# A change to a kernel

A Trainium2 kernel in Tile. Each change is traced through the code before it is run; then its result is given, and at the end why.

## The inputs

From the reference program:

~~~python
D_MODEL = 1024
BATCH = 1
SEQ = 256
DEPTH = 1
CONV_WIDTH = 512
CONV_K = 31
HGRN_HEADS = 4
HGRN_DK = 128
HGRN_DV = 128
HGRN_KW = HGRN_HEADS * HGRN_DK
HGRN_VW = HGRN_HEADS * HGRN_DV
CHUNK = 64
MEM_LEN = 256
XA_HEADS = 4
XA_HEAD_DIM = D_MODEL // XA_HEADS
N_GROUPS = 4
EXPERTS_PER_GROUP = 8
N_EXPERTS = N_GROUPS * EXPERTS_PER_GROUP
TOP_K = 2
D_FF = 512
EPS = 1e-6
ROUTER_BIAS_SCALE = 0.01
_COLS = (CONV_WIDTH, CONV_WIDTH, HGRN_KW, HGRN_KW, HGRN_VW, HGRN_VW, D_MODEL, D_MODEL)
IN_COLS = sum(_COLS)
SPLITS = [sum(_COLS[:i]) for i in range(1, len(_COLS))]
DEPTH_2 = 2
GRID_W = 64
CTX_LEN = 256
HEAD_DIM = 64
NA_HEADS = D_MODEL // 2 // HEAD_DIM
NA_WIN_ROWS = 8
NA_WIN_COLS = 16
DIFF_HEAD_DIM = 64
DIFF_V_DIM = 2 * DIFF_HEAD_DIM
DIFF_HEADS = D_MODEL // 2 // DIFF_V_DIM
NA_WIDTH = NA_HEADS * HEAD_DIM
DIFF_QK_WIDTH = DIFF_HEADS * 2 * DIFF_HEAD_DIM
DIFF_V_WIDTH = DIFF_HEADS * DIFF_V_DIM
ATTN_OUT_WIDTH = NA_WIDTH + DIFF_V_WIDTH
CONV_WIDTH_2 = 3
def setup_inputs(seed=0):
    out = dict(first_inputs(seed))
    for name, value in second_inputs(seed + 1).items():
        if name != "x":
            out[name + "_2"] = value
    return out
def setup_inputs(seed=0):
    import zlib
    import numpy as np
    out = dict(_drawn_inputs(seed))
    spreads = {}
    factors = {'norm_mix_g': 2.85,
     'conv_ln_b': 13.709,
     'hgrn_onorm_g': 5.743,
     'norm_xa_g': 8.0,
     'norm_mem_g': 3.864,
     'router_group_b': 64.0,
     'router_expert_b': 21.376,
     'na_rpb_2': 4.899,
     'conv_b': 8.0,
     'conv_ln_g': 8.0,
     'norm_ffn_g': 8.0}
    for name, (base, spread) in spreads.items():
        noise = np.random.default_rng([zlib.crc32(name.encode()), seed]).standard_normal(out[name].shape)
        drawn = base * np.exp(spread * noise) if base else spread * noise
        out[name] = jnp.asarray(drawn.astype(out[name].dtype))
    for name, factor in factors.items():
        out[name] = (out[name] * factor).astype(out[name].dtype)
    return out
~~~

## The kernel

This version passes the check below. Parts that the changes do not touch are left out, as marked.

~~~python
from contextlib import ExitStack, contextmanager, nullcontext
from functools import partial
from itertools import chain, cycle, islice
import numpy as np
import concourse.bass as bass
import concourse.tile as tile
from concourse import mybir
from concourse.bass import ds
F32 = mybir.dt.float32
F32R = mybir.dt.float32r
I32 = mybir.dt.int32
U8 = mybir.dt.uint8
# ... lines 13 to 17 left out
T = 256
D = 1024
KO = 8
EPS = 1e-6
CAP = 64
NE = 32
# ... lines 24 to 40 left out
_COLS = {}
_o = 0
for _n, _k in [
    ("norm_mix_g", 8), ("conv_b", 4), ("conv_ln_g", 4), ("conv_ln_b", 4), ("conv_w", 124),
    ("hgrn_onorm_g", 1), ("norm_xa_g", 8), ("norm_mem_g", 8), ("norm_ffn_g", 8),
    ("final_norm_g", 8), ("mod_b_2", 144), ("norm_g_2", 48),
    ("diff_subln_g_2", 1), ("conv_w_2", 24), ("final_g_2", 8),
]:
    _COLS[_n] = (_o, _k)
    _o += _k
NCOLS = _o
# ... lines 52 to 64 left out
def _constants():
    p = np.arange(128)
    def fill(table, n, **parts):
# ... lines 68 to 72 left out
    same = (p[:, None] // 64) == (p[None, :] // 64)
    row, colm = p[:, None], p[None, :]
    main = fill(
# ... lines 76 to 88 left out
    hgrn = fill(_CHGRN, NCHGRN, tri=same & (row <= colm), sfx=same & (row > colm), **lev)
# ... lines 90 to 99 left out
    rope = fill(_CROPE, NCROPE, perm=perm, cos=np.cos(ang).T[i], sin=np.sin(ang).T[i])
    return main, hgrn, rope, np.ascontiguousarray(masks.transpose(1, 0, 2)).reshape(128, -1)
def lay(inp):
# ... lines 103 to 110 left out
    a["cols"] = np.concatenate([_cols(np.ascontiguousarray(vec[n])) for n in _COLS], axis=1)
# ... lines 112 to 126 left out
    for n in ("gate", "up", "down"):
# ... lines 128 to 134 left out
    for n in ("gate", "up"):
# ... lines 136 to 147 left out
    st = np.clip(cc - 8, 0, 48)
# ... lines 149 to 154 left out
def kl(t, n=None):
    return [t[:, k] for k in range(n or t.shape[1])]
def two(ps):
    return ps.rearrange("p (a t) -> p a t", a=2)
class Stream:
    def __init__(self, prog, pieces, whole=False):
        self.p, self.pieces, self.raw, self.parts, self.whole = prog, pieces, {}, {}, whole
        self.nl = self.ns = 0
    def load(self, i):
        p = self.p
        while self.nl <= min(i, len(self.pieces) - 1):
            src = self.pieces[self.nl]
            raw = p.wtile("whole" if self.whole else "raw")
            p.nc.sync.dma_start(raw[:, : src.shape[-1]], src)
            self.raw[self.nl] = raw
            self.nl += 1
    def split(self, i):
        p = self.p
        while self.ns <= min(i, len(self.pieces) - 1):
            self.load(self.ns)
            n = self.pieces[self.ns].shape[-1]
            raw, hi, lo = self.raw.pop(self.ns)[:, :n], p.wtile("hi")[:, :n], p.wtile("lo")[:, :n]
            p.nc.scalar.copy(hi, raw)
            p.nc.vector.tensor_tensor(lo, raw, hi.bitcast(F32), op=ALU.subtract)
            self.parts[self.ns] = (hi, lo)
            self.ns += 1
    def get(self, i):
        if self.whole:
            self.load(i)
            return self.raw.pop(i), None
        self.split(i)
        return self.parts.pop(i)
class Prog:
    def __init__(self, ctx, tc, A, out, dbg=None):
        self.tc, self.nc, self.A, self.out, self.dbgs = tc, tc.nc, A, out, dbg or {}
        self.ctx = ctx
        self.cp = ctx.enter_context(tc.tile_pool(name="cp", bufs=1))
# ... lines 192 to 197 stand in the diff
    @contextmanager
    def behind(self, level, fill=False):
        cur, was = self.tc.cur_priority, self.fill
        self.tc.cur_priority, self.fill = cur + int(level * 1000000), fill or level >= 1 or self.fill
        yield
        self.tc.cur_priority, self.fill = cur, was
    @contextmanager
    def front(self):
        cur, self.tc.cur_priority = self.tc.cur_priority, 1
        yield
        self.tc.cur_priority = cur
    def tag(self, tag):
        return "f" + tag if self.fill else tag
    def wtile(self, part):
        pool, tag, bufs = (self.bp, "f" + part, FBUFS) if self.fill else (self.wp, "w" + part, self.bufs)
        if part == "whole":
            tag, bufs = ("f" + next(self.turns), {part: 1}) if self.fill else ("wraw", {part: self.bufs["raw"]})
        return pool.tile([128, 1024], F32R if part in ("hi", "lo") else F32, name=tag, tag=tag, bufs=bufs[part])
    def dbg(self, name, ap):
        if name in self.dbgs:
            self.nc.sync.dma_start(self.dbgs[name], ap)
    def ps(self, name="ps"):
        if self.fill:
            return self.pp.tile([128, 512], F32, name=name, tag="fps", bufs=1)
        return self.pp.tile([128, 512], F32, name=name, tag="ps", bufs=3)
    def cps(self, name="cps"):
        return self.pp.tile([128, 512], F32, name=name, tag="cps", bufs=4)
    def col(self, name, i=0):
        o, _ = _COLS[name]
        return self.cols[:, o + i : o + i + 1]
    def con(self, name):
        o, k = _CONST[name]
        return self.const[:, o : o + k]
    def stream(self, w, items, whole=False):
        pieces, where = [], []
        for o, n in items:
            if pieces and pieces[-1][1] == o and o + n - pieces[-1][0] <= 1024:
                pieces[-1] = (pieces[-1][0], o + n)
            else:
                pieces.append((o, o + n))
            where.append((len(pieces) - 1, o - pieces[-1][0]))
        st = Stream(self, [w[:, a:b] for a, b in pieces], whole)
        last = -1
        for (i, o), (_, n) in zip(where, items):
            if i != last:
                hi, lo = st.get(i)
                last = i
            yield hi[:, o : o + n], None if whole else lo[:, o : o + n]
    def split(self, hi, lo, src):
        self.nc.scalar.copy(hi, src)
        self.nc.vector.tensor_tensor(lo, src, hi.bitcast(F32), op=ALU.subtract)
    def mm3(self, ps, wh, wl, xh, xl, start, stop, **k):
        mm = self.nc.tensor.matmul
        if wl is None:
            mm(ps, wh, xh, start=start, stop=stop, **k)
            return
# ... lines 254 to 261 stand in the diff
        nc.scalar.copy(zh[:, :, T : T + 1], sh)
        nc.vector.tensor_tensor(zh[:, :, T + 1 : T + 2], sh, zh[:, :, T : T + 1].bitcast(F32), op=ALU.subtract)
        def add(k):
            nc.scalar.activation(zh[:, k, 0:T], x[k], AF.Copy, scale=g(k))
            nc.vector.scalar_tensor_tensor(zl[:, k], x[k], g(k), zh[:, k, 0:T].bitcast(F32), op0=ALU.mult, op1=ALU.subtract)
        return add, zh, zl
    def lin_ahead(self, st, z, ev):
        _, zh, zl = z
        nc, mm = self.nc, self.nc.tensor.matmul
        got = [next(st) for _ in range(2)]
        banks = [self.cps() for _ in range(2)]
        for ks in (range(KO - 2), range(KO - 2, KO)):
            for (hi, lo), ps in zip(got, banks):
                for k in ks:
                    s = slice(k * 128, (k + 1) * 128)
                    mm(ps[:, 0 : T + 2], hi[:, s], zh[:, k], start=(k == 0), stop=False, skip_group_check=True)
                    mm(ps[:, 0:T], hi[:, s], zl[:, k], start=False, stop=False, skip_group_check=True)
                    mm(ps[:, 0 : T + 2], lo[:, s], zh[:, k], start=False, stop=(k == KO - 1), skip_group_check=True)
        t = self.sp.tile([128, 2 * T], F32, name="za", tag="sg", bufs=3)
        b = self.xp.tile([128, 2], F32, name="zb", tag="zb")
        for j, ps in enumerate(banks):
            v = t[:, j * T : (j + 1) * T]
            nc.vector.tensor_tensor(v, ps[:, 0:T], self.rs, op=ALU.mult)
            nc.vector.tensor_reduce(b[:, j : j + 1], ps[:, T : T + 2], axis=AX.X, op=ALU.add)
            nc.scalar.activation(v, v, AF.Identity, bias=b[:, j : j + 1])
        ev(2, t)
    def lin_steps(self, w, nts, ktot, xh, xl, n, evac, k0=0, z=None, nz=2):
        ko = len(xh)
        per = 512 // n
        st = self.stream(w, [((t * ktot + k0 + k) * 128, min(8, ko - k) * 128) for t in nts for k in range(0, ko, 8)], xl is None)
        for i in range(len(nts)):
            if z and i < nz:
                if i % 2 == 0:
                    self.lin_ahead(st, z, partial(evac, i))
                yield
                continue
            if i % per == 0:
                bank = self.ps()
            ps = bank[:, (i % per) * n : (i % per + 1) * n]
            for k in range(0, ko, 8):
                hi, lo = next(st)
# ... lines 303 to 312 left out
            if i % per == per - 1:
                with self.front() if self.fill else nullcontext():
                    evac(i - per + 1, per, bank)
            yield
    def lin(self, *a, **k):
        for _ in self.lin_steps(*a, **k):
            self.tick()
    def tick(self):
        if self.bg is not None:
            self.bg -= 1
            if self.bg <= 0:
                with self.behind(0, fill=True):
                    if next(self.csteps, 0) == 0:
                        self.bg = None
        if self.pace and not self.fill:
            self.credit += self.pace
            while self.credit >= 1 and self.blocks < 144:
                self.credit -= 1
                self.mods_to((self.blocks + 1) / 4)
    def rows(self, w, blocks, ko, nb=512, whole=False):
        st = self.stream(w, [((b * ko + k) * nb, nb) for b in blocks for k in range(ko)], whole)
        for b in blocks:
            for k in range(ko):
                yield (b, k, *next(st))
    def tok_steps(self, w, blocks, nb, xh, xl, evac):
        for b, k, hi, lo in self.rows(w, blocks, KO, nb, xl is None):
# ... lines 339 to 341 left out
            if k == 0:
                banks = [self.ps() for _ in range(nt * nb // 512)]
# ... lines 344 to 351 left out
            if k == KO - 1:
                with self.front() if self.fill else nullcontext():
                    evac(b, banks)
            if k % 4 == 3:
                yield
    def lin_tok(self, *a):
        for _ in self.tok_steps(*a):
            pass
    def lin_blk(self, w, blocks, xh, xl, evac):
        ko = len(xh)
        for b, k, hi, lo in self.rows(w, blocks, ko, whole=xl is None):
            if k == 0:
                tiles = [self.cps() for _ in range(4)]
# ... lines 365 to 369 left out
    def stats(self, mean, count, bank=None, early=True):
        bank = bank or self.ps
        st = {"ps": bank("pms"), "i": 0}
        nc = self.nc
        def add(src, s=None):
            n = (src if s is None else s).shape[-1]
            i, st["i"], st["n"] = st["i"], st["i"] + 1, n
            if s is None:
                s = self.sp.tile([128, n], F32, name="sq", tag=self.tag("sq" if n == T else "sg"),
                                 bufs=1 if self.fill else 2 if n == T else 3)
# ... lines 380 to 400 left out
    def spread(self, cols, bank):
        r = bank("prs")
        for t in range(cols.shape[-1]):
            self.nc.tensor.matmul(
                r[:, t * 128 : (t + 1) * 128], cols[:, t : t + 1].broadcast_to([128, 128]), self.con("ident"),
# ... lines 406 to 409 left out
        add, end = self.stats(mean, len(srcs), bank, False)
# ... lines 411 to 413 left out
    def xpart(self, tag):
        return self.xp.tile([128, 2 * KO * (T + 1)], F32R, name=tag, tag=tag)
    def parts(self, tag):
        t = self.xpart(tag)[:, 0 : 2 * KO * T].rearrange("p (a k t) -> p a k t", a=2, k=KO)
        return t[:, 0], t[:, 1]
    def norm(self, x, g, xh=None, xl=None, keep=None, shift=None, st=None, rs=False):
# ... lines 420 to 424 left out
        for k in range(KO):
            y = keep[k] if keep else self.sp.tile([128, T], F32, name="ny", tag=self.tag("ny"), bufs=1 if self.fill else 2)
            nc.vector.scalar_tensor_tensor(y, x[k], g(k), r, op0=ALU.mult, op1=ALU.mult)
            if keep:
                if shift:
                    nc.scalar.activation(y, y, AF.Identity, bias=shift(k))
                continue
            if shift is None:
                self.split(xh[k], xl[k], y)
            else:
                nc.scalar.activation(xh[k], y, AF.Identity, bias=shift(k))
                nc.vector.scalar_tensor_tensor(
                    xl[k], y, shift(k), xh[k].bitcast(F32), op0=ALU.add, op1=ALU.subtract
                )
    def setup(self):
        nc = self.nc
        self.x = self.cp.tile([128, KO, T], F32, name="x")
        xv = self.A["xT"].rearrange("p (k t) -> p k t", k=KO)
        self.const = self.cp.tile([128, NCONST], F32, name="const")
# ... lines 444 to 446 left out
        self.cols = self.cp.tile([128, NCOLS], F32, name="cols")
        nc.sync.dma_start(self.cols, self.A["cols"])
        self.xk = kl(self.x)
        self.modt = [
            (self.cp.tile([128, 72], F32, name=f"mo{i}"), self.cp.tile([128, 40], F32, name=f"mc{i}") if i == 0 else None)
            for i in range(2)
        ]
    def mixer(self):
        nc, tc, A, sp = self.nc, self.tc, self.A, self.sp
        stt, tt_, mm = nc.vector.scalar_tensor_tensor, nc.vector.tensor_tensor, nc.tensor.matmul
        ident = self.con("ident")
        with ExitStack() as st:
# ... lines 459 to 464 left out
            self.norm(self.xk, lambda k: self.col("norm_mix_g", k), xh, xl, st=self.first_stats(half)[1])
# ... lines 466 to 472 left out
            with self.behind(0.0001):
                nc.sync.dma_start(lbt, A["lb"])
            lb, omlb = l0, l1
            with self.behind(0.0004):
# ... lines 477 to 583 left out
            o, _ = _COLS["conv_w"]
            def conv(cs):
                for c in cs:
                    for j in range(31):
                        wj = self.cols[:, o + c * 31 + j : o + c * 31 + j + 1]
# ... lines 589 to 592 left out
            with self.behind(0.002):
# ... lines 594 to 599 left out
            for hp in range(2):
# ... lines 601 to 614 left out
                nc.scalar.activation(y, ps, AF.Copy, scale=self.col("hgrn_onorm_g"))
# ... lines 616 to 639 left out
            for c in range(4):
                tt_(cu[:, c], r, cu[:, c], op=ALU.mult)
                nc.scalar.activation(
                    cu[:, c], cu[:, c], AF.Silu, bias=self.col("conv_ln_b", c), scale=self.col("conv_ln_g", c)
# ... lines 644 to 653 left out
            self.lin(A["w_mix_out"], range(8), KO, kl(mhl[:, 0]), kl(mhl[:, 1]), T, self.ev_add(self.x_stats()))
            self.dbg("x1", self.x)
    def first_stats(self, half):
        add, end = self.stats("m1024", 2, early=False)
# ... lines 658 to 669 left out
    def unscaled(self, gain, tiles):
        zh, zl = (kl(a) + kl(b) for a, b in (tiles[0:2], tiles[2:4]))
        nc = self.nc
        def add(k):
            nc.scalar.activation(zh[k], self.xk[k], AF.Copy, scale=self.col(gain, k))
            nc.vector.scalar_tensor_tensor(
                zl[k], self.xk[k], self.col(gain, k), zh[k].bitcast(F32), op0=ALU.mult, op1=ALU.subtract
# ... lines 677 to 679 left out
        self.st = self.stats("m1024", KO)
# ... lines 681 to 686 left out
        st = self.stats("m1024", KO, early=False)
# ... lines 688 to 691 left out
    def ev_add(self, sums):
        def ev(nt, cnt, ps):
            self.nc.vector.tensor_tensor(self.x[:, nt : nt + 2], two(ps), self.x[:, nt : nt + 2], op=ALU.add)
            for k in range(nt, nt + 2):
                sums(k)
        return ev
    def memory(self):
# ... lines 699 to 701 left out
        mh = self.cyp.tile([128, 2, KO, T], F32, name="mh", tag="cy")
        mh, self.sqs = kl(mh[:, 0]), mh[:, 1]
        yield
        self.norm(kl(mem), lambda k: self.col("norm_mem_g", k), keep=mh, st=self.whole_stats(mem, self.sqs)[1])
        yield
# ... lines 707 to 713 left out
        yield
    def cross(self):
        nc, tc, A, sp = self.nc, self.tc, self.A, self.sp
        stt = nc.vector.scalar_tensor_tensor
        with ExitStack() as st:
            mp = st.enter_context(tc.tile_pool(name="xa", bufs=1, reuse_waits="tile"))
# ... lines 720 to 722 left out
            o_, _ = _COLS["norm_ffn_g"]
            nc.vector.tensor_tensor(
                rw, rw, self.cols[:, o_ : o_ + KO, None].broadcast_to([128, KO, 36]), op=ALU.mult
# ... lines 726 to 735 left out
            def first(h):
# ... lines 737 to 747 left out
                for i in range(2):
                    nc.scalar.activation(
                        p[:, i], ps[:, i * T : (i + 1) * T], AF.Exp, bias=m[:, i : i + 1], scale=rq[:, i : i + 1],
# ... lines 751 to 775 left out
            for h in range(4):
                for _ in islice(st_q, 2):
# ... lines 778 to 781 left out
            def ahead(k):
                s = sp.tile([128, T], F32, name="sq", tag="sq", bufs=2)
                nc.scalar.activation(s, self.x[:, k], AF.Square)
                for tt in range(2):
                    ts = slice(tt * 128, (tt + 1) * 128)
                    for o, n, a, b in ((tt * 36, 36, self.x[:, k, ts], rw[:, k]), (72 + tt, 1, s[:, ts], self.con("m1024"))):
                        nc.tensor.matmul(
                            self.lg[:, o : o + n], a, b, start=(k == 0 and o == 0), stop=(k == KO - 1), skip_group_check=True
                        )
                nc.scalar.activation(xg[k], self.x[:, k], AF.Copy, scale=self.col("norm_ffn_g", k))
                if k == 5:
                    w = sp.tile([128, 1], F32, name="warm", tag="warm", bufs=2)
                    nc.scalar.activation(w, s[:, 0:1], AF.Sqrt)
            self.lin(A["xa_o"], range(8), KO, kl(oh), kl(ol), T, self.ev_add(ahead))
            self.dbg("x2", self.x)
    def moe(self):
        nc, tc, A, sp = self.nc, self.tc, self.A, self.sp
        tt_, stt, mm = nc.vector.tensor_tensor, nc.vector.scalar_tensor_tensor, nc.tensor.matmul
        ident = self.con("ident")
        with ExitStack() as st:
# ... lines 802 to 815 left out
            for tt in range(2):
                for k4 in range(2):
# ... lines 818 to 823 left out
                    nc.scalar.activation(th[:, tt, s], ps, AF.Copy, scale=sd[:, tt : tt + 1])
# ... lines 825 to 889 left out
            for e in range(NE + 1):
                order += [(e, "gate"), (e, "up")] if e < NE else []
# ... lines 892 to 899 left out
            with tc.If(cnt > CAP), self.behind(1):
# ... lines 901 to 907 left out
                fh = [a for _ in range(4) for a in kl(two(xt("fh")))]
# ... lines 909 to 919 left out
                with tc.For_i(0, NE, 1) as e:
# ... lines 921 to 923 left out
                    gh = [a for _ in range(2) for a in kl(two(xt("gh")))]
# ... lines 925 to 932 left out
                    def dyn(n):
                        return A[n][ds(e, 1)].rearrange("o p n -> (o p) n")
                    self.lin_blk(dyn("moe_gate"), range(1), fh, None, ev_g)
                    self.lin_blk(dyn("moe_up"), range(1), fh, None, ev_u)
                    self.lin_blk(dyn("moe_down"), range(2), gh, None, ev_d)
            iw = [mp.tile([128, 2, 129], F32, name=f"iw{i}") for i in range(2)]
            for t in iw:
                for tt in range(2):
                    nc.scalar.copy(t[:, tt, 0:128], ident)
            y = [self.cps("y") for _ in range(4)]
            iota = self.con("iota")[:, None, :].broadcast_to([128, 2, 64])
            def gather(g):
                P = mp.tile([128, 2, 4, 128], F32R, name="P", tag="P")
                for j in range(4):
                    for tt in range(2):
                        nc.vector.tensor_scalar(
                            P[:, tt, j].rearrange("p (l s) -> p l s", l=2), iota, val[:, tt, 4 * g + j : 4 * g + j + 1],
                            None, ALU.is_equal,
                        )
                X = []
                PX[g] = P, X
                for k in range(KO):
                    ps = self.ps("pg")
                    for i, t in enumerate((th, tl)):
                        for tt in range(2):
                            mm(ps[:, i * 256 : (i + 1) * 256], t[:, tt, k * 128 : (k + 1) * 128], P[:, tt, :, 0:64],
                               start=(tt == 0), stop=(tt == 1))
                    X.append(xt("X", F32R))
                    nc.scalar.copy(
                        X[k].rearrange("p (e l s) -> p l e s", e=4, l=2), ps.rearrange("p (l e s) -> p l e s", l=2, e=4)
                    )
                    yield
            PX, todo = {}, {}
            def beside(e):
                with self.behind(0, fill=True):
                    if e < E_0:
                        return
                    self.credit += R_MOE / 4
                    while self.credit >= 1:
                        self.credit -= 1
                        next(self.csteps, None)
            def up(e):
                g, j = e // 4, e % 4
                P, X = PX[g]
                for tt in range(2):
                    nc.vector.tensor_copy(iw[e % 2][:, tt, 128:129], cw[:, tt, e : e + 1])
                ps = self.ps("pt")
                for tt in range(2):
                    mm(ps[:, tt * 129 : tt * 129 + 129], P[:, tt, j].bitcast(F32), iw[e % 2][:, tt], start=True, stop=True)
                PT = mp.tile([128, T], F32R, name="PT", tag="PT", bufs=2)
                pt3 = ps[:, 0:258].rearrange("p (a t) -> p a t", a=2)
                nc.scalar.copy(two(PT), pt3[:, :, 0:128])
                ws = sp.tile([128, 1], F32, name="ws", tag="ws", bufs=3)
                nc.vector.tensor_reduce(ws, pt3[:, :, 128:129].rearrange("p a t -> p t a"), axis=AX.X, op=ALU.add)
                ahead = gather(g + 1) if j == 3 and g < NE // 4 - 1 else iter(())
                gu = []
                for i in range(2):
                    ps = self.ps("pgu")
                    for k in range(KO):
                        if k % 2 == 0:
                            parts = S.get(at[e, ("gate", "up")[i]] + k // 2)
                        for n, w in enumerate(parts):
                            mm(ps, X[k][:, j * 128 : (j + 1) * 128], w[:, k % 2 * 512 : k % 2 * 512 + 512], start=(k == 0 and n == 0),
                               stop=(k == KO - 1 and n == 1))
                        if k % 2:
                            next(ahead, None)
                    s = mp.tile([128, 512], F32, name=f"s{i}", tag=f"s{i}")
                    nc.scalar.copy(s, ps)
                    gu.append(s)
                    beside(e)
                todo[e] = gu, PT, ws
            def hidden(e):
                gu, PT, ws = todo[e]
                ps = self.ps("pf")
                for i in range(2):
                    for f in range(4):
                        mm(ps[:, i * 256 + f * 64 : i * 256 + f * 64 + 64], gu[i][:, f * 128 : (f + 1) * 128],
                           self.con("fold"), start=True, stop=True)
                hid = mp.tile([128, 4, 64], F32, name="hid", tag="hid", bufs=2)
                nc.scalar.activation(hid, ps[:, 0:256].rearrange("p (f s) -> p f s", f=4), AF.Silu)
                tt_(hid, ps[:, 256:512].rearrange("p (f s) -> p f s", f=4), hid, op=ALU.mult)
# ... lines 1014 to 1016 left out
            def down(e):
                H, PT, ws = todo.pop(e)
                for c in range(2):
                    ps = self.ps("pd")
                    for f in range(4):
                        if f % 2 == 0:
                            parts = S.get(at[e, "down"] + c * 2 + f // 2)
                        for n, w in enumerate(parts):
                            mm(ps, H[:, f], w[:, f % 2 * 512 : f % 2 * 512 + 512], start=(f == 0 and n == 0),
                               stop=(f == 3 and n == 1))
                    oh = mp.tile([128, 512], F32R, name="oh", tag="oh", bufs=2)
                    ol = mp.tile([128, 512], F32R, name="ol", tag="ol", bufs=2)
                    nc.scalar.activation(oh, ps, AF.Copy, scale=ws)
                    stt(ol, ps, ws, oh.bitcast(F32), op0=ALU.mult, op1=ALU.subtract)
                    for d4 in range(4):
                        d = 4 * c + d4
                        o = y[d // 2][:, (d % 2) * T : (d % 2) * T + T]
                        w = slice(d4 * 128, (d4 + 1) * 128)
                        mm(o, oh[:, w], PT, start=(e == 0 and d % 2 == 0), stop=False, skip_group_check=True)
                        mm(o, ol[:, w], PT, start=False, stop=(e == NE - 1), skip_group_check=True)
                    beside(e)
            for _ in gather(0):
                pass
            for e in range(NE):
                up(e)
                if e:
                    down(e - 1)
                hidden(e)
            down(NE - 1)
            ps = self.ps("pms")
            w2 = mp.tile([128, KO, 2], F32, name="w2")
            o_, _ = _COLS["final_norm_g"]
            g = self.cols[:, o_ : o_ + KO]
            nc.vector.tensor_copy(w2[:, :, 0:1], self.con("m1024")[:, None, :].broadcast_to([128, KO, 1]))
            stt(w2[:, :, 1], g, self.con("m1024"), g, op0=ALU.mult, op1=ALU.mult)
            def sums(k):
                s = sp.tile([128, T], F32, name="sq", tag="sq", bufs=2)
                nc.scalar.activation(s, self.x[:, k], AF.Square)
                for tt in range(2):
                    mm(ps[:, 2 * tt : 2 * tt + 2], s[:, tt * 128 : (tt + 1) * 128], w2[:, k],
                       start=(k == 0 and tt == 0), stop=(k == KO - 1), skip_group_check=True)
# ... lines 1058 to 1064 stand in the diff
            a, b = (ps[:, 0:4].rearrange("p (t i) -> p i t", i=2)[:, i] for i in range(2))
            nc.vector.tensor_scalar(sd[:, 0:2], a, self.con("eps"), None, ALU.add)
            stt(sd[:, 2:4], sd[:, 0:2], self.con("eps"), b, op0=ALU.mult, op1=ALU.add)
            nc.scalar.activation(sd, sd, AF.Sqrt)
            nc.vector.reciprocal(sd, sd)
            r = self.spread(sd, self.ps)
            r1, r2 = r[:, 0:T], r[:, T:512]
            self.r1, self.r2 = r1, r2
            self.dbg("x3", self.x)
    def mods(self, i, nctx):
        nc = self.nc
        mo, mc = self.modt[i]
        bo, _ = _COLS["mod_b_2"]
        for c in range(72):
            raw = self.mtile()
            nc.sync.dma_start(raw, self.A["mod"][i, c])
            accs = [(self.sc, mo, raw)]
            if c // 8 < nctx:
                accs = [(self.scx, mc, self.junk)] + accs
            for s, d, o in accs:
                nc.vector.scalar_tensor_tensor(
                    o, raw, 1.0, s, op0=ALU.mult, op1=ALU.mult, accum_out=d[:, c : c + 1]
                )
            if c % 4 == 3:
                cs = slice(c - 3, c + 1)
                b = self.cols[:, bo + i * 72 + c - 3 : bo + i * 72 + c + 1]
                for _, d, _ in accs:
                    nc.vector.tensor_tensor(d[:, cs], d[:, cs], b, op=ALU.add)
            yield
    def prep(self, i, j, mo, gate=True, pr=None):
        nc = self.nc
        o, _ = _COLS["norm_g_2"]
        g = self.cols[:, o + (3 * i + j) * 8 : o + (3 * i + j) * 8 + 8]
        if pr is None:
            pr = self.pr = self.cp.tile([128, 16], F32, name="pr", tag="pr", bufs=4)
            nc.vector.scalar_tensor_tensor(
                pr[:, 0:8], mo[:, (3 * j + 1) * 8 : (3 * j + 2) * 8], 1.0, g, op0=ALU.add, op1=ALU.mult
            )
        b = (3 * j + 2) * 8
        if gate and b < mo.shape[-1]:
            nc.vector.tensor_scalar_mul(pr[:, 8:16], mo[:, b : b + 8], 1.0 if j == 1 else 0.5)
        return (
            lambda k: pr[:, k : k + 1],
            lambda k: mo[:, 3 * j * 8 + k : 3 * j * 8 + k + 1],
            lambda k: pr[:, 8 + k : 9 + k],
        )
    def ffn_steps(self, mp, idx, xk, xh, xl, gate, step, sgt, st=None, z=None, nxt=None):
        nc, A = self.nc, self.A
        flat = lambda a, f: a[:, f : f + 2].rearrange("p a t -> p (a t)")
        for b0 in range(0, 11, step):
# ... lines 1115 to 1118 left out
            for b in range(nb):
# ... lines 1120 to 1129 left out
                yield from self.lin_steps(A["ffn_gate"][idx], (f, f + 1), KO, xh, xl, T, ev_g, z=f < ZG and z)
                yield from self.lin_steps(A["ffn_up"][idx], (f, f + 1), KO, xh, xl, T, ev_u, z=f < ZU and z)
            nz = b0 + step >= 11 and nxt and nxt()
            yield from self.lin_steps(
                A["ffn_down"][idx], range(8), FF, kl(hs[0], 2 * nb), xl and kl(hs[1], 2 * nb), T,
                self.ev_res(xk, gate, b0 + step >= 11 and st, nz), k0=2 * b0
            )
    def ev_res(self, xk, gate, st=None, z=None):
        def ev(nt, c, ps):
            for j in range(c):
                self.nc.vector.scalar_tensor_tensor(
                    xk[nt + j], ps[:, j * T : (j + 1) * T], gate(nt + j), xk[nt + j], op0=ALU.mult, op1=ALU.add
                )
                if st:
                    st[0](xk[nt + j])
                if z:
                    z[0](nt + j)
        return ev
    def ffn(self, idx, xk, scale, shift, gate, step=11, st=None, then=None, z=None, tag="xa", nxt=None):
        with ExitStack() as es:
            mp = es.enter_context(self.tc.tile_pool(name=f"f{idx}", bufs=1, reuse_waits="tile"))
            xh, xl = map(kl, self.parts(tag))
            self.norm(xk, scale, xh, xl, shift=shift, st=st, rs=z)
            if then:
                then()
            self.st = self.stats("m1024", KO, self.cps)
            sg = lambda: self.sp.tile([128, 512], F32, name="sg", tag="sg", bufs=3)
            for _ in self.ffn_steps(mp, idx, xk, xh, xl, gate, step, sg, self.st, z, nxt):
                self.tick()
    def context(self):
        nc = self.nc
        mc = self.modt[0][1]
        xc = self.bp.tile([128, KO, T], F32, name="xc")
        nc.sync.dma_start(xc, self.A["ctxT"].rearrange("p (k t) -> p k t", k=KO))
        xk = self.xc = kl(xc)
        st = self.whole_stats(xc, self.sqs)
        st[1](False)
        yield
        scale, shift, gate = self.prep(0, 0, mc)
        y = self.cyp.tile([128, 2, KO, T], F32R, name="y", tag="cy")
        yh, yl = kl(y[:, 0]), kl(y[:, 1])
        self.norm(xk, scale, yh, yl, shift=shift, st=st[1])
# ... lines 1172 to 1177 stand in the diff
        self.cx = kl(y[:, 0]), kl(y[:, 1])
        self.norm(xk, scale, *self.cx, shift=shift)
        yield
    def attn(self, xk, scale, shift, gate, st=None, z=None, tag="xa", out="xb", nxt=None):
        nc, tc, A, sp = self.nc, self.tc, self.A, self.sp
        tt_, stt, mm = nc.vector.tensor_tensor, nc.vector.scalar_tensor_tensor, nc.tensor.matmul
        ident = self.con("ident")
        w = A["at_t"]
        with ExitStack() as es:
            mp = es.enter_context(tc.tile_pool(name="at", bufs=1, reuse_waits="tile"))
            qa, qb = mp.tile([128, 4, T], F32, name="qa"), mp.tile([128, 4, T], F32, name="qb")
            ka, kb = mp.tile([128, 4, 512], F32, name="ka"), mp.tile([128, 4, 512], F32, name="kb")
            va, vb = mp.tile([128, 4, 512], F32, name="va"), mp.tile([128, 4, 512], F32, name="vb")
            rc = mp.tile([128, NCROPE], F32, name="rc")
            nc.sync.dma_start(rc, A["crope"])
            lamv = mp.tile([128, 2, 2, 64], F32, name="lamv")
            nc.sync.dma_start(lamv, A["lamv"].rearrange("p (a b d) -> p a b d", a=2, b=2))
            le = mp.tile([128, 2], F32, name="le")
            nlam = mp.tile([128, 1], F32, name="nlam")
            tt_(lamv[:, :, 0], lamv[:, :, 0], lamv[:, :, 1], op=ALU.mult)
            nc.vector.tensor_reduce(le, lamv[:, :, 0], axis=AX.X, op=ALU.add)
            nc.scalar.activation(le, le, AF.Exp)
            tt_(nlam, le[:, 1:2], le[:, 0:1], op=ALU.subtract)
            nc.vector.tensor_scalar_add(nlam, nlam, -LAM_INIT)
            xh, xl = map(kl, self.parts(tag))
            self.norm(xk, scale, xh, xl, shift=shift, st=st, rs=z)
            bh, bl = ([list(t) for t in zip(*x)] for x in ((xh, self.cx[0]), (xl, self.cx[1])))
            o_, k_ = _CROPE["perm"]
            perm = rc[:, o_ : o_ + k_]
            cos, sin = rc[:, 128:384], rc[:, 384:640]
            def rope(dst, ps, scale=1.0):
                r = mp.tile([128, T], F32, name="rr", tag="rr", bufs=2)
                nc.scalar.activation(r, ps, AF.Copy, scale=scale)
                p2 = self.ps("pr")
                mm(p2[:, :T], perm, r, start=True, stop=True)
                t = mp.tile([128, T], F32, name="rt", tag="rt", bufs=2)
                tt_(t, p2[:, :T], sin, op=ALU.mult)
                tt_(r, r, cos, op=ALU.mult)
                tt_(dst, t, r, op=ALU.add)
            halves = (slice(0, 64), slice(64, 128))
            def ev_qa(nt, c, ps):
                nc.scalar.activation(qa[:, nt : nt + 2], two(ps), AF.Copy, scale=0.125)
# ... lines 1220 to 1265 left out
            def diff1(h):
                pn = []
                for tt in range(2):
                    p0, z0 = expo(scores(qb, kb, 0, h, tt))
                    p1, z1 = expo(scores(qb, kb, 1, h, tt))
                    tt_(z1, z1, nlam, op=ALU.mult)
                    nc.vector.tensor_scalar_mul(p0, p0, z0)
# ... lines 1273 to 1285 left out
            def diff2(h, pn):
# ... lines 1287 to 1304 left out
                for i in range(2):
# ... lines 1306 to 1311 left out
                    nc.scalar.activation(oh[:, d], y, AF.Copy, scale=1.0 - LAM_INIT)
# ... lines 1313 to 1318 left out
            rest = chain(*(
# ... lines 1320 to 1327 left out
            for one, two_, h, n in jobs:
                pn = one(h)
                for _ in islice(rest, n):
# ... lines 1331 to 1336 left out
            nz = nxt and nxt()
            self.st = self.stats("m1024", KO)
            self.lin(A["at_o"], range(8), KO, kl(oh), kl(ol), T, self.ev_res(xk, gate, self.st, nz))
    def convmix(self, xk, scale, shift, gate, st=None, z=None, tag="xa", out="xb", nxt=None):
        nc, tc, A, sp = self.nc, self.tc, self.A, self.sp
        tt_, stt = nc.vector.tensor_tensor, nc.vector.scalar_tensor_tensor
        with ExitStack() as es:
# ... lines 1344 to 1346 left out
            self.norm(xk, scale, xh, xl, shift=shift, st=st, rs=z)
# ... lines 1348 to 1350 left out
            o, _ = _COLS["conv_w_2"]
            def ev_h(nt, c, ps):
                tt_(u[:, nt : nt + 2, 1 : T + 1], two(ps), u[:, nt : nt + 2, 1 : T + 1], op=ALU.mult)
                for k in range(nt, nt + 2):
                    wj = [self.cols[:, o + j * 8 + k : o + j * 8 + k + 1] for j in range(3)]
# ... lines 1356 to 1367 left out
            nz = nxt and nxt()
            self.st = self.stats("m1024", KO, self.cps)
            self.lin(A["cm_out"], range(8), KO, kl(yh), kl(yl), T, self.ev_res(xk, gate, self.st, nz))
    def buffers(self, pool, stack, **k):
        self.bufs, self.wp = k, pool(stack, "wp", bufs=1)
    def mtile(self):
        if self.pace is not None:
            return self.wtile("raw")
        return self.bp.tile([128, 1024], F32, name="mraw", tag=next(self.mturns))
# ... lines 1377 to 1384 left out
    def mods_to(self, n):
        while self.blocks < 4 * n:
            self.blocks += 1
            next(self.mgen)
    def run(self, stages):
        tc = self.tc
        pool = lambda st, name, **k: st.enter_context(tc.tile_pool(name=name, reuse_waits="tile", **k))
        (mo, mc), (mo1, _) = self.modt
        self.blocks = 0
        self.mgen = chain(self.mods(0, 5), self.mods(1, 0))
        cyp = ExitStack()
        self.cyp = pool(cyp, "cyp", bufs=1, side="right")
        with ExitStack() as right:
            with ExitStack() as left:
                self.bp = pool(right, "bp", bufs=1, side="right")
                self.buffers(pool, left, raw=3, hi=4, lo=3)
                self.kvm = pool(left, "kvm", bufs=1)
                m = self.memory()
                for level in (0.0001, 0.0002):
                    with self.behind(level, fill=True):
                        next(m)
                self.csteps = self.context()
                with self.behind(CL, fill=True):
                    next(self.csteps)
                with self.behind(2):
                    self.sc = self.cp.tile([128, D], F32, name="sc")
                    self.condition(0, self.sc)
                    self.context_condition(self.kvm, "v")
                    self.mods_to(M_X)
                with self.behind(1):
                    next(m)
                self.mzp = pool(left, "mz", bufs=1)
                self.mixer()
                with ExitStack() as mq:
                    scx = pool(mq, "scx", bufs=1, side="right")
                    with self.behind(C_N):
                        if M_A > M_X:
                            self.context_condition(scx, "scx")
                        self.mods_to(max(M_X, min(6, M_A)))
                        next(self.csteps)
                    with self.behind(2):
                        self.mods_to(M_A)
                    if "cross" in stages:
                        self.cross()
            if "moe" in stages:
                with ExitStack() as left:
                    self.buffers(pool, left, raw=6, hi=6, lo=4)
                    self.moe()
            if "second" not in stages:
                return
            self.buffers(pool, self.ctx, raw=6, hi=4, lo=3)
            self.xp = pool(self.ctx, "xp", bufs=1)
# ... lines 1437 to 1446 stand in the diff
                        self.xk[k], self.xk[k], self.col("final_norm_g", k), self.r1, op0=ALU.mult, op1=ALU.mult
                    )
                self.dbg("y", self.x)
                self.bg = BG_0
            nxt = {}
            def prep(i, j, tag):
                def f():
# ... lines 1454 to 1460 stand in the diff
                        return self.prep(i, j, m, True, pr)
# ... lines 1462 to 1468 stand in the diff
        self.pace = R_AT
        self.attn(self.xk, *nxt["c"](), **z(), tag="xa", out="xb", nxt=prep(0, 2, "xa"))
        cyp.close()
        self.pace = R_1
        self.dbg("z2", self.x)
        self.ffn(1, self.xk, *nxt["c"](), **z(), tag="xb", nxt=prep(1, 0, "xa"))
        self.dbg("z3", self.x)
        self.pace = R_2
        self.ffn(2, self.xk, *nxt["c"](), **z(), tag="xb", nxt=prep(1, 1, "xa"))
        self.convmix(self.xk, *nxt["c"](), **z(), tag="xb", out="xa", nxt=prep(1, 2, "xb"))
        self.ffn(3, self.xk, *nxt["c"](), **z(), tag="xa")
        self.norm(self.xk, lambda k: self.col("final_g_2", k), keep=self.xk, st=self.st[1])
    def finish(self):
        o = self.out.rearrange("p (k t) -> p k t", k=KO)
        for k in range(0, KO, 2):
            self.nc.sync.dma_start(o[:, k : k + 2], self.x[:, k : k + 2])
STAGES = ("mixer", "cross", "moe", "second")
def build(tc, A, out, dbg=None, stages=STAGES):
    with ExitStack() as ctx:
        p = Prog(ctx, tc, A, out, dbg)
        p.setup()
        p.run(stages)
        p.finish()
def kernel(**inputs):
    import concourse.bacc as bacc
    from concourse.bass_utils import run_bass_kernel_spmd as run
    a = lay(inputs)
    nc = bacc.Bacc("TRN2", target_bir_lowering=False, num_devices=1)
    A = {
        k: nc.dram_tensor(f"in_{k}_dram", v.shape, mybir.dt.from_np(v.dtype), kind="ExternalInput").ap()
        for k, v in a.items()
    }
    out = nc.dram_tensor("out_0_dram", (128, KO * T), F32, kind="ExternalOutput").ap()
    with tile.TileContext(nc) as tc:
        build(tc, A, out)
    r = run(nc, [{f"in_{k}_dram": v for k, v in a.items()}], core_ids=[0])
    y = np.asarray(r.results[0]["out_0_dram"])
    return np.ascontiguousarray(y.reshape(128, KO, T).transpose(2, 1, 0)).reshape(1, T, D)
~~~

## The check

Each version is built for the chip and then run in the instruction-level simulator with its race detector on. The run must end, and the outputs must be finite and agree with the reference within bounds. A version can fail by a data race, a semaphore race, a deadlock, NaN or inf, wrong values, a read of memory that it has not written, or a refusal by the build. The simulator fills memory that was never written with NaN and refuses most reads of bytes that still belong to an earlier tile. Tile gives a tile its slot at its first write; tiles of one tag take their slots in the order in which the code first writes them, while other ready work may be reordered; a deadlock over slots is found when the kernel is built.

## Change 1, to the kernel above

~~~diff
--- before.py
+++ after.py
@@ -192,6 +192,7 @@
         self.sp = ctx.enter_context(tc.tile_pool(name="sp", bufs=2))
         self.pp = ctx.enter_context(tc.tile_pool(name="pp", bufs=1, space=PSUM))
         self.fill, self.pace, self.credit = False, None, 0.0
+        self.context_done = False
         self.bg = None
         self.turns = cycle(("raw", "hi", "lo"))
         self.mturns = cycle(("hh", "hl"))
@@ -254,8 +255,7 @@
         mm(ps, wh, xh, start=start, stop=False, **k)
         mm(ps, wh, xl, start=False, stop=False, **k)
         mm(ps, wl, xh, start=False, stop=stop, **k)
-    def ahead(self, tag, x, g, shift):
-        t = self.xpart(tag)
+    def ahead(self, t, x, g, shift):
         zh, zl = t[:, 0 : KO * (T + 2)].rearrange("p (k t) -> p k t", k=KO), t[:, KO * (T + 2) :].rearrange("p (k t) -> p k t", k=KO)
         nc = self.nc
         sh = shift.rearrange("p (k o) -> p k o", o=1)
@@ -1058,7 +1058,19 @@
                 if k == 5:
                     w = sp.tile([128, 1], F32, name="warm", tag="warm", bufs=2)
                     nc.scalar.activation(w, s[:, 0:1], AF.Sqrt)
-            add = self.ev_add(sums)
+            with self.behind(0, fill=True):
+                while not self.context_done:
+                    next(self.csteps)
+            mo = self.modt[0][0]
+            self.c0 = self.prep(0, 0, mo)
+            pr = self.cp.tile([128, KO], F32, name="prf")
+            tt_(pr, self.pr[:, 0:KO], g, op=ALU.mult)
+            self.c0 = (lambda k: pr[:, k : k + 1],) + self.c0[1:]
+            self.z0 = self.ahead(self.cyp.tile([128, 2 * KO * (T + 1)], F32R, name="z0", tag="cy"), self.xk, self.c0[0], mo[:, 0:8])
+            def both(k):
+                sums(k)
+                self.z0[0](k)
+            add = self.ev_add(both)
             for d in range(4):
                 add(2 * d, 2, y[d])
             sd = sp.tile([128, 4], F32, name="sd", tag="sd", bufs=2)
@@ -1172,6 +1184,7 @@
         yield
         sg = lambda: self.bp.tile([128, 512], F32, name="fsg", tag="fsg")
         yield from self.ffn_steps(self.bp, 0, xk, yh, yl, gate, 2, sg)
+        self.context_done = True
         self.mods_to(10)
         scale, shift, _ = self.prep(0, 1, mc)
         y = self.cyp.tile([128, 2, KO, T], F32R, name="y", tag="cy")
@@ -1437,10 +1450,6 @@
             self.pace = R_0
             if M_A < 10:
                 self.context_condition(pool(right, "scx", bufs=1, side="right"), "scx")
-            fo, _ = _COLS["final_norm_g"]
-            scale, shift, gate = self.prep(0, 0, mo)
-            pr = self.cp.tile([128, KO], F32, name="prf")
-            self.nc.vector.tensor_tensor(pr, self.pr[:, 0:KO], self.cols[:, fo : fo + KO], op=ALU.mult)
             def rest():
                 for k in range(KO):
                     self.nc.vector.scalar_tensor_tensor(
@@ -1454,7 +1463,7 @@
                     n = 18 * i + 6 * j
                     self.mods_to(n + 4)
                     m = (mo, mo1)[i]
-                    nxt["z"] = self.ahead(tag, self.xk, self.prep(i, j, m, False)[0], m[:, 3 * j * 8 : 3 * j * 8 + 8])
+                    nxt["z"] = self.ahead(self.xpart(tag), self.xk, self.prep(i, j, m, False)[0], m[:, 3 * j * 8 : 3 * j * 8 + 8])
                     pr = self.pr
                     def rest():
                         self.mods_to(n + 6)
@@ -1462,7 +1471,7 @@
                     nxt["c"] = rest
                     return nxt["z"]
                 return f
-            self.ffn(0, self.xk, lambda k: pr[:, k : k + 1], shift, gate, st=lambda: self.r2, then=rest, tag="xa",
+            self.ffn(0, self.xk, *self.c0, st=lambda: self.r2, then=rest, z=self.z0, tag="xa",
                      nxt=prep(0, 1, "xb"))
             self.dbg("z1", self.x)
         z = lambda: dict(st=self.st[1], z=nxt["z"])
~~~

### Trace

1. Hunks in order.
   - Hunk 1 adds the Python flag `self.context_done = False`. It touches no buffer.
   - Hunk 2 makes `ahead` take a tile `t` instead of a tag. The views `zh`, `zl` are unchanged.
   - Hunk 3, at the end of `moe`, drains `self.csteps` until the flag is set, calls `prep(0, 0, mo)`, makes `prf`, and allocates `z0` from `self.cyp` under tag `"cy"` with shape [128, 4112] F32R. It then hooks `self.z0[0](k)` into `ev_add` through `both`.
   - Hunk 4 sets the flag in `context` after its `ffn_steps`.
   - Hunk 5 removes the old `prep(0, 0, mo)` and `prf` from `run`.
   - Hunk 6 passes `self.xpart(tag)` to `ahead` for the later blocks.
   - Hunk 7 calls `ffn(0, ...)` with `*self.c0` and `z=self.z0`.

2. Shape of `z0`. KO*(T+2) = 8*258 = 2064 and 2*KO*(T+1) = 2*8*257 = 4112, so `zl` gets 4112-2064 = 2048 = 8*256. The split is exact. The `"cy"` slot was sized by [2, 8, 256] = 4096 elements (16384 bytes) and becomes 16448 bytes, so growth is 64 bytes per partition. No space sum is needed.

3. Legality of the new operands. `zh[:, :, T:T+1]` is written by ScalarE from `sh`, a view of `mo[:, 0:8]` as [128, 8, 1]. `zh[:, :, T+1:T+2]` is written by VectorE. Then `add(k)` writes `zh[:, k, 0:T]` and `zl[:, k]` from `x[k]` and `g(k)`. All of these are SBUF operands on engines that reach SBUF. Columns 256 and 257 of each `zh[:, k]` are read by `lin_ahead` as `zh[:, k]` with width T+2 and are written first by the two lines above. Nothing here is unwritten.

4. Who writes `mo[:, 0:24]` before `prep(0, 0, mo)`? `mods(0, 5)` writes column c of `mo` in order, and `context` calls `self.mods_to(10)`, meaning 40 blocks, right after setting the flag. Columns 0 to 39 cover shift 0:8, scale 8:16 and gate 16:24. `prep` therefore reads written columns. Whether `self.scx` is already right for blocks up to 40 depends on `M_A`, a constant whose line is left out, so no finding rests on it.

5. Values. The x entering block 0 is x*final_norm_g*r1, and the old `pr` was scale*final_norm_g applied to raw x with `r2` as the row factor. The new `prf` uses `g = self.cols[:, o_ : o_ + KO]` with `o_` from `"final_norm_g"`. The parameter `g` of `gather` and the local `g` of `up` do not rebind it. `both(k)` runs after the `tensor_tensor` that completes `self.x[:, k]`, so `add(k)` reads the summed x. `rest` rewrites x only later, under `then()`, which is a tracked dependency. The formula holds.

6. The name `self.xp` is created in `run` after `moe`. The new call in `moe` no longer uses `xpart`, so no missing attribute arises there. `lin_ahead` uses `self.xp` only from `ffn(0)` on.

7. Slots of tag `"cy"`. The pool is `pool(cyp, "cyp", bufs=1, side="right")`, and no `"cy"` tile overrides `bufs`, so the tag has exactly one slot. Its tiles in the passing code are three:
   - `mh` in `memory`;
   - the first `y` in `context` (`yh`, `yl`);
   - the second `y` in `context`, which becomes `self.cx`.

   The question is where `z0` falls among them.

8. Running the drain by hand. `while not self.context_done: next(self.csteps)`.
   - A first trip, if it is not also the last, resumes inside `ffn_steps`, issues some matmuls and yields. The flag stays False.
   - A middle trip, if there is one, does the same for another tile of gate, up or down.
   - The last trip resumes past the final `yield` of the last `lin_steps`, and `ffn_steps` returns. The generator does not stop there. It runs `self.context_done = True`, `self.mods_to(10)`, `prep(0, 1, mc)`, `y = self.cyp.tile(... tag="cy")`, `self.cx = ...` and `self.norm(xk, scale, *self.cx, shift=shift)`, then reaches the next `yield`.

   No `yield` stands between the flag and that norm. So when the `while` test next sees True, the writes of the second `y` have already been issued.

9. The other entry. If `beside` had already advanced `self.csteps` past the flag during the expert loop, the `while` body runs zero times, and `self.cx` was written even earlier. Both entries give one write order for `"cy"`: `mh`, first `y`, `self.cx`, `z0`.

10. Does `z0` get a slot? With one slot, its first write, `nc.scalar.copy(zh[:, :, T : T + 1], sh)`, needs `self.cx` released. A release follows all accessors of a tile. The readers of `self.cx` are in `attn`: `bh, bl = ([list(t) for t in zip(*x)] for x in ((xh, self.cx[0]), (xl, self.cx[1])))`, which pairs it with `xh`, `xl` for the projections. The projection calls themselves are in left-out lines, but `bh` and `bl` are the only printed route by which `self.cx` is consumed.

11. Could those reads run early and free the slot? `attn` is called after `self.ffn(0, ...)`. Its projections write PSUM tiles from `ps` or `cps`, whose tags rotate through 3 and 4 slots and are first written in code order. The `ffn(0)` tiles of those tags come before them, among them the `self.cps()` banks of `lin_ahead`. Those banks are written by matmuls whose moving operand is `zh[:, k]` of `z0`. Also, `xh` of `attn` is the norm of x after block 0. So the reads of `self.cx` cannot overtake `ffn(0)`.

12. The cycle closes. `z0` waits for the release of `self.cx`; that release waits for `attn`'s projections; those wait for `ffn(0)`; `ffn(0)` waits for `z0`. A higher priority for either side changes nothing, because the slot order follows the writes. In the old code the order ended at `self.cx`, which waited only for the first `y`, already read out by the context `ffn_steps`.

13. Remaining places. `self.prep` in `moe` takes a `"pr"` tile from `cp` with `bufs=4`. Context's `prep(0, 1, mc)` takes another, and its reads end with the cx norm, so that rotation adds no similar cycle by itself. Hunk 6 is a pure move of `xpart` to the caller.

14. Weighing. Shapes, formula and written columns hold. The single `"cy"` slot is asked for by `z0` while `self.cx` must live beyond `z0`'s own consumer, on every schedule and with either entry into the drain. A cycle over slots is found when the kernel is built, before any value is computed. The forecast is a deadlock.

Verdict before the run: it deadlocks (chance of passing: 4 in 100).

### Result

The version deadlocked.

~~~text
DeadlockException: Deadlock detected!
Tile z0_12522 (needed by I-12523, InstTensorCopy from kernel.py::262) is waiting for a slot of tag 'cy' of pool 'cyp' (bufs=1); all of that tag's slots are held by y_12445.
Tile whi_12798 (needed by I-12800, InstTensorCopy from kernel.py::177) is waiting for a slot of tag 'whi' (without tag= or offset=, a tile's tag is its name) of pool 'wp' (bufs=4); all of that tag's slots are held by whi_12650, whi_12656, whi_12724, whi_12730.
Tile wlo_12731 (needed by I-12733, InstTensorTensor from kernel.py::178) is waiting for a slot of tag 'wlo' (without tag= or offset=, a tile's tag is its name) of pool 'wp' (bufs=3); all of that tag's slots are held by wlo_12651, wlo_12657, wlo_12725.
Tile wraw_12978 (needed by I-12979, InstDMACopy from kernel.py::168) is waiting for a slot of tag 'wraw' (without tag= or offset=, a tile's tag is its name) of pool 'wp' (bufs=6); all of that tag's slots are held by wraw_12728, wraw_12796, wraw_12802, wraw_12870, wraw_12876, wraw_12948.
If the tiles on a line above must be live at the same time, raise bufs= for their tag or give some of them another tag.
  line 1511, in kernel: with tile.TileContext(nc) as tc:
~~~

## Trying a fix

Steps 8, 10 and 12 found this: `z0_12522` waits for the sole `cy` slot of `cyp` (bufs=1), held by `y_12445`, the second `y`. A repair must let `z0` precede that `y` on both entries: yield at the flag, and `beside` stopping there.

~~~diff
--- before.py
+++ after.py
@@ -971,5 +971,6 @@
                     while self.credit >= 1:
                         self.credit -= 1
-                        next(self.csteps, None)
+                        if not self.context_done:
+                            next(self.csteps, None)
             def up(e):
                 g, j = e // 4, e % 4
@@ -1186,4 +1187,5 @@
         yield from self.ffn_steps(self.bp, 0, xk, yh, yl, gate, 2, sg)
         self.context_done = True
+        yield
         self.mods_to(10)
         scale, shift, _ = self.prep(0, 1, mc)
~~~

The order for `cy` becomes `mh`, first `y`, `z0`, second `y`; the last waits only for the `lin_ahead` reads in `ffn(0)`. Columns 0 to 23 of `mo` were written with those of `mc` that context's first `prep` needed. `tick` must finish `self.csteps` before `attn`, which rests on the left-out `BG_0`. Another risk is `self.rs` in `norm`'s left-out lines: `r2` lies in PSUM, as do the banks. Space stays as it was, bar 64 bytes. A pass is likelier than not. Chance of passing: 77 in 100.

The patched version passed the check.

The run confirms both hunks together; neither was tested alone, and the patched version was not run on a chip. The patch cures the fault for the check and keeps the change. It gives up issuing the `self.cx` norm during `moe`; that now has to fit between `z0`'s last reads and `attn`. The forecast's reliance on `BG_0` is a guess at a left-out value. The reordering is not the only repair, though the try says that a repair must let `z0` go first: a separate tag for `z0` would also remove the wait on `self.cx`, untested, if there is room for 16384 more bytes per partition.

## Why change 1 failed

A one-slot tag is handed over in the order of first writes, as stated under the check, and a tile's release waits for all its accessors. With one slot, a tile that has a reader which must wait for the next tile's consumer must therefore be written after that next tile, or one of the two needs another slot or tag. Before the change the context's last tile was also the last in its tag, so no tile of that tag waited for its release.

On a chip. The build stops while the instructions are being ordered, so no program exists and nothing reaches a chip.

The trace in hindsight. Steps 8 to 12 decided it. Step 9's case, that `beside` may already have passed the flag, rests on `R_MOE` and `E_0`, whose values are not printed; the guard in the patched version covers that entry. Step 11 leans on left-out projection lines; the message bears out that the slot was still held. Step 4's doubt over `M_A` stays open for the failing version. In the patched version `self.mods_to(10)` comes after the `yield`, so the drain in `moe` no longer reaches it.

To carry over. When a new tile joins a one-slot tag whose other tiles are written inside a generator, follow each `next` to the following `yield`, and check that no access of the tile then holding the slot has to wait for the new tile's own consumer.
